# A change to a kernel

A Trainium2 kernel in Tile. Each change is traced through the code before it is run; then its result is given, and at the end why.

## The inputs

From the reference program:

~~~python
D_MODEL = 1024
BATCH = 1
SEQ = 512
DEPTH = 2
DEC_BATCH = 8
DEC_SEQ = 1
PAST_LEN = 4096
PAGE_SIZE = 128
D_INNER = D_MODEL
N_HEADS = 4
HEAD_DIM = D_INNER // N_HEADS
MCONV_W = 4
CCONV_W = 31
CHUNK = 64
N_SPLITS = 7
EPS = 1e-6
kernel_name = "hybrid_mlstm_conformer_conv_decode_step"
_first_inputs = setup_inputs
~~~

The reference program's inputs, by name, type and shape:

~~~text
x_prompt: float32 [1, 512, 1024]
x_sample: float32 [8, 1, 1024]
c_prompt: float32 [1, 1024]
c_sample: float32 [8, 1024]
state_mlstm_C: float32 [2, 8, 4, 256, 256]
state_mlstm_n: float32 [2, 8, 4, 256]
state_mlstm_m: float32 [2, 8, 4]
state_mlstm_conv: float32 [2, 8, 3, 1024]
state_conv: float32 [2, 8, 30, 1024]
w_ada: float32 [2, 1024, 3072]
b_ada: float32 [2, 3072]
norm_w: float32 [2, 1024]
w_in: float32 [2, 1024, 7168]
mconv_w: float32 [2, 4, 1024]
mconv_b: float32 [2, 1024]
w_q: float32 [2, 4, 256, 256]
w_k: float32 [2, 4, 256, 256]
w_v: float32 [2, 4, 256, 256]
w_gate: float32 [2, 3072, 8]
b_gate: float32 [2, 8]
gn_w: float32 [2, 1024]
skip: float32 [2, 1024]
w_br_m: float32 [2, 1024, 1024]
cconv_w: float32 [2, 31, 1024]
cconv_b: float32 [2, 1024]
cln_w: float32 [2, 1024]
cln_b: float32 [2, 1024]
w_br_c: float32 [2, 1024, 1024]
w_out: float32 [2, 1024, 1024]
final_norm_w: float32 [1024]
~~~

## The kernel

This version passes the check below.

~~~python
from contextlib import ExitStack
import numpy as np
import concourse.bacc as bacc
import concourse.bass as bass
import concourse.tile as tile
from concourse import mybir
from concourse.bass_utils import run_bass_kernel_spmd
from concourse.masks import make_identity
F32 = mybir.dt.float32
F32R = mybir.dt.float32r
I32 = mybir.dt.int32
AF = mybir.ActivationFunctionType
ALU = mybir.AluOpType
AX = mybir.AxisListType
PSUM = bass.MemoryType.PSUM
DRAM = bass.MemoryType.DRAM
L = 2
D = 1024
KT = D // 128
TP = 512
TS = 8
T = TP + TS
HT = T // 2
QT = T // 4
H = 4
DH = 256
V1 = DH + 1
W4 = 4
W31 = 31
S0 = 24
EPS = 1e-6
NEG = -1e30
NPAIR = 40
RAWB = 2
S8B = 3
WB = 3
T5B = 4
LOW = 1000
KO = 5
O_BADA = 0
O_NORM = 24
O_WG = 0
O_MCB = O_WG + 192
O_GN = O_MCB + 8
O_SKIP = O_GN + 8
O_CCB = O_SKIP + 8
O_CLW = O_CCB + 8
O_CLB = O_CLW + 8
O_MCW = O_CLB + 8
O_CCW = O_MCW + KT * W4
NV = O_CCW + KT * W31
PR_GAB = 0
PR_XM = 8
PR_ZM = 12
PR_GMB = 16
PR_ZC = 24
PR_GC = 28
PR_BRC = 32
PR_OUT = 36
def build(nc, tc, ctx, ap):
    def pool(name, bufs=1, **kw):
        return ctx.enter_context(tc.tile_pool(name=name, bufs=bufs, **kw))
    const = pool("const")
    big = pool("big")
    wts = pool("wts")
    s8 = pool("s8")
    tmp = pool("tmp")
    sml = pool("sml")
    psp = pool("psp", space=PSUM)
    dr = pool("dr", space=DRAM)
    v, s, g, te = nc.vector, nc.scalar, nc.gpsimd, nc.tensor
    ident = const.tile([128, 128], F32, name="ident")
    make_identity(nc, ident)
    sel32 = const.tile([128, 32], F32, name="sel32")
    selt = tmp.tile([128, 32], F32, tag="t520", bufs=T5B, name="selt")
    v.tensor_tensor(out=sel32, in0=ident[:, 0:32], in1=ident[:, 32:64], op=ALU.add)
    v.tensor_tensor(out=selt, in0=ident[:, 64:96], in1=ident[:, 96:128], op=ALU.add)
    v.tensor_tensor(out=sel32, in0=sel32, in1=selt, op=ALU.add)
    unused = const.tile([128, 1], F32, name="unused")
    v.tensor_reduce(out=unused, in_=sel32[:, 0:S0], op=ALU.add, axis=AX.X)
    ones = const.tile([128, 128], F32, name="ones")
    v.memset(ones, 1.0)
    selg = const.tile([128, 48], F32, name="selg")
    v.memset(selg, 0.0)
    v.tensor_copy(selg[:, 0:16].rearrange("p (i h) -> p i h", i=4),
                  sel32[:, 0:4].unsqueeze(1).to_broadcast([128, 4, 4]))
    v.tensor_copy(selg[:, 32:48].rearrange("p (i h) -> p i h", i=4),
                  sel32[:, 4:8].unsqueeze(1).to_broadcast([128, 4, 4]))
    selr = const.tile([48, 16], F32R, name="selr")
    v.memset(selr.bitcast(F32), 0.0)
    s.copy(selr[0:16], ident[0:16, 0:16])
    s.copy(selr[32:48], ident[0:16, 0:16])
    identr = const.tile([128, 128], F32R, name="identr")
    s.copy(identr, ident)
    mneg0 = tmp.tile([128, 128], F32, tag="t520", bufs=T5B, name="mneg0")
    g.memset(mneg0, 0.0)
    g.affine_select(out=mneg0, in_=mneg0, pattern=[[1, 128]], compare_op=ALU.is_ge,
                    fill=NEG, base=0, channel_multiplier=-1)
    mneg = const.tile([128, 128], F32R, name="mneg")
    s.copy(mneg, mneg0)
    mk = const.tile([16, TP], F32, name="mk")
    g.memset(mk, 1.0)
    mkv = mk.rearrange("p (b c) -> p b c", b=4)
    g.affine_select(out=mkv, in_=mkv, pattern=[[4, 4], [0, 128]], compare_op=ALU.is_gt,
                    fill=0.0, base=4, channel_multiplier=-1)
    fnw = const.tile([128, KT], F32, name="fnw")
    nc.sync.dma_start(fnw, ap["fnw"])
    zq = const.tile([128, KT * TS * TS + 32], F32, name="zq")
    v.memset(zq, 0.0)
    ur = const.tile([48, TP], F32R, name="ur")
    v.memset(ur.bitcast(F32), 0.0)
    vtok = const.tile([128, V1], F32, name="vtok")
    v.memset(vtok, 1.0)
    def pm(name, tag="m", bufs=3):
        return psp.tile([128, 512], F32, tag=tag, bufs=bufs, name=name)
    HALF = (slice(0, HT), slice(HT, T))
    def t520(name):
        return tmp.tile([128, T], F32, tag="t520", bufs=T5B, name=name)
    def rsqrt(vv, shape, tag):
        yi = sml.tile(shape, I32, tag="yi" + tag, bufs=1, name="yi")
        t = sml.tile(shape, F32, tag="yt" + tag, bufs=1, name="yt")
        y = yi.bitcast(F32)
        v.tensor_scalar(out=yi, in0=vv.bitcast(I32), scalar1=-0.5, scalar2=1597463007.0,
                        op0=ALU.mult, op1=ALU.add)
        for _ in range(3):
            v.tensor_tensor(out=t, in0=y, in1=y, op=ALU.mult)
            v.scalar_tensor_tensor(out=t, in0=t, scalar=-0.5, in1=vv, op0=ALU.mult, op1=ALU.mult)
            v.scalar_tensor_tensor(out=y, in0=t, scalar=1.5, in1=y, op0=ALU.add, op1=ALU.mult)
        return y
    def split_w(src, n, w=1024):
        out = []
        for i in range(n):
            sl = wts.tile([128, w], F32, tag="raw", bufs=RAWB, name="raw")
            nc.sync.dma_start(sl, src[:, i * w:(i + 1) * w])
            hi = wts.tile([128, w], F32R, tag="whi", bufs=WB, name="whi")
            lo = wts.tile([128, w], F32R, tag="wlo", bufs=WB, name="wlo")
            s.copy(hi, sl)
            g.tensor_tensor(out=lo, in0=sl, in1=hi.bitcast(F32), op=ALU.subtract)
            out.append((hi, lo))
        return out
    def dense(w, xh, xl, nk, evac):
        hi, lo = w
        for c in range(2):
            p = pm("pd", "d")
            n = 0
            for k in range(nk):
                ws = slice(k * 128, (k + 1) * 128)
                for a, b in ((hi, xh), (hi, xl), (lo, xh)):
                    mm = te.matmul(p[:, 0:HT], a[:, ws], b[:, k, HALF[c]], start=(n == 0), stop=(n == 3 * nk - 1))
                    n += 1
            evac(HALF[c], p[:, 0:HT])
        return mm
    def col_sums(acc, src, first, last):
        for j in range(4):
            te.matmul(acc[32 * j:32 * j + 32, 0:QT], ones[:, 0:32], src[:, j * QT:(j + 1) * QT],
                      start=first, stop=last)
    def col_bcast(src, name):
        ps = []
        for c in range(2):
            p = pm(name)
            for j in range(2):
                te.matmul(p[:, j * QT:(j + 1) * QT],
                          ident[:, 64 * c + 32 * j:64 * c + 32 * j + 1].to_broadcast([128, 128]), src,
                          start=True, stop=True)
            ps.append(p[:, 0:HT])
        return ps
    def sum_sq(x):
        acc = pm("rms")
        for k in range(KT):
            sq = t520("sq")
            s.activation(sq, x[:, k, :], AF.Square)
            col_sums(acc, sq, k == 0, k == KT - 1)
        return acc
    def rstd_of(acc):
        var = sml.tile([128, QT], F32, tag="var", bufs=1, name="var")
        v.tensor_scalar(out=var, in0=acc[:, 0:QT], scalar1=1.0 / D, scalar2=EPS, op0=ALU.mult, op1=ALU.add)
        return rsqrt(var, [128, QT], "q")
    cT = const.tile([128, KT, 32], F32, name="cT")
    v.memset(cT, 0.0)
    cin = tmp.tile([128, KT, 9], F32, tag="t520", bufs=T5B, name="cin")
    nc.sync.dma_start(cin, ap["cT"])
    s.activation(cT[:, :, 0:9], cin, AF.Silu)
    def dense_pair(w0, w1, xh, xl, evac0, evac1, hook):
        accs = []
        for i, w in enumerate((w0, w1)):
            for c in range(2):
                p = pm("pd", "d") if i == 0 else pm("pd", "cv", 2)
                accs.append((w, c, p, (evac0, evac1)[i]))
        def step(acc, k):
            (hi, lo), c, p, _ = acc
            ws = slice(k * 128, (k + 1) * 128)
            for i, (a, b) in enumerate(((hi, xh), (hi, xl), (lo, xh))):
                te.matmul(p[:, 0:HT], a[:, ws], b[:, k, HALF[c]], start=(k == 0 and i == 0),
                          stop=(k == KT - 1 and i == 2))
        for k in range(KO):
            for acc in accs:
                step(acc, k)
            hook(k)
        for acc in accs:
            for k in range(KO, KT):
                step(acc, k)
            acc[3](HALF[acc[1]], acc[2][:, 0:HT])
    def ada_start(l):
        avec = sml.tile([128, 32], F32, tag="avec", bufs=2, name="avec")
        nc.sync.dma_start(avec, ap["avec"][l])
        mod = sml.tile([128, 24, 9], F32, tag="mod", bufs=2, name="mod")
        sa = sml.tile([128, KT, 9], F32, tag="sa", bufs=2, name="sa")
        return avec, mod, sa
    def ada_load(l, c, tag):
        raw = big.tile([128, 4, 2, 512], F32, tag=tag, name="wada")
        for kp in range(0, 4, 2):
            nc.sync.dma_start(raw[:, kp:kp + 2], ap["w_ada"][l, c, kp:kp + 2].rearrange("a p k c -> p a k c"))
        return raw
    def ada_chunk(l, adas, c, tag, ps=("m", 3)):
        return ada_mul(adas, c, ada_load(l, c, tag), ps)
    def ada_mul(adas, c, raw, ps=("m", 3)):
        vec, mod, sa = adas
        acc = pm("ada", *ps)
        for k in range(KT):
            r = 32 * (k % 4)
            te.matmul(acc[r:r + 32, :], cT[:, k, :], raw[:, k // 2, k % 2, :], start=(k < 4), stop=(k >= 4))
        asb = t520("asb")
        s.copy(asb[:, 0:512], acc)
        def tail():
            pt = pm("adat", *ps)
            ks = slice(c * 4, c * 4 + 4)
            for i in range(4):
                te.matmul(pt[:, i * 9:i * 9 + 9], asb[:, i * 128:(i + 1) * 128], sel32[:, 0:9], start=True, stop=True)
            v.tensor_tensor(out=mod[:, ks, :], in0=pt[:, 0:36].rearrange("p (m r) -> p m r", r=9),
                            in1=vec[:, O_BADA + c * 4:O_BADA + c * 4 + 4].unsqueeze(2).to_broadcast([128, 4, 9]),
                            op=ALU.add)
            if c in (2, 3):
                o = (c - 2) * 4
                v.scalar_tensor_tensor(out=sa[:, o:o + 4, :], in0=mod[:, ks, :], scalar=1.0,
                                       in1=vec[:, O_NORM + o:O_NORM + o + 4].unsqueeze(2).to_broadcast([128, 4, 9]),
                                       op0=ALU.add, op1=ALU.mult)
        return tail
    def pcol(vec, o, k):
        return vec[:, o + k:o + k + 1]
    def split_act(hi, lo, src, eng=None):
        s.copy(hi, src)
        (eng or v).tensor_tensor(out=lo, in0=src, in1=hi.bitcast(F32), op=ALU.subtract)
    x = big.tile([128, KT, T], F32, tag="xc", name="x")
    for k in range(0, KT, 2):
        nc.sync.dma_start(x[:, k:k + 2], ap["x"][:, k:k + 2])
    acc = sum_sq(x)
    x_src = ap["x"]
    adas = ada_start(0)
    for l in range(L):
        avec, mod, sa = adas
        if l == 0:
            raws = [ada_load(l, 2, "q"), ada_load(l, 0, "v")]
        w01 = split_w(ap["wst"][l, PR_GAB], 2)
        rb = col_bcast(rstd_of(acc), "rb")
        if l == 0:
            raws += [ada_load(l, 3, "k"), ada_load(l, 1, "q")]
            for k in range(KT):
                for c in range(2):
                    v.tensor_tensor(out=x[:, k, HALF[c]], in0=x[:, k, HALF[c]], in1=rb[c], op=ALU.mult)
            for i in range(2):
                ada_mul(adas, 2 - 2 * i, raws[i], ("d", 3))()
        hh = big.tile([128, KT, T], F32R, tag="hh", name="hh")
        hl = big.tile([128, KT, T], F32R, tag="hl", name="hl")
        def norm_in(k):
            t = t520("hx")
            if l == 0:
                s.activation(hh[:, k, 0:TP], x[:, k, 0:TP], AF.Identity, scale=sa[:, k, 0:1], bias=mod[:, k, 0:1])
                v.tensor_scalar(out=t[:, 0:TP], in0=x[:, k, 0:TP], scalar1=sa[:, k, 0:1], scalar2=mod[:, k, 0:1],
                                op0=ALU.mult, op1=ALU.add)
                v.tensor_tensor(out=hl[:, k, 0:TP], in0=t[:, 0:TP], in1=hh.bitcast(F32)[:, k, 0:TP], op=ALU.subtract)
            else:
                for c in range(2):
                    v.scalar_tensor_tensor(out=t[:, HALF[c]], in0=x[:, k, HALF[c]], scalar=sa[:, k, 0:1], in1=rb[c],
                                           op0=ALU.mult, op1=ALU.mult)
                s.activation(hh[:, k, 0:TP], t[:, 0:TP], AF.Identity, bias=mod[:, k, 0:1])
                v.scalar_tensor_tensor(out=hl[:, k, 0:TP], in0=t[:, 0:TP], scalar=mod[:, k, 0:1],
                                       in1=hh.bitcast(F32)[:, k, 0:TP], op0=ALU.add, op1=ALU.subtract)
            if k % 4 == 0:
                ks = slice(k, k + 4)
                hs = sml.tile([128, 4, TS], F32, tag="hs", bufs=2, name="hs")
                v.tensor_tensor(out=hs, in0=x[:, ks, TP:T], in1=sa[:, ks, 1:9], op=ALU.mult)
                if l:
                    v.tensor_tensor(out=hs, in0=hs, in1=rb[1][:, HT - TS:HT].unsqueeze(1).to_broadcast([128, 4, TS]),
                                    op=ALU.mult)
                v.tensor_tensor(out=hs, in0=hs, in1=mod[:, ks, 1:9], op=ALU.add)
                split_act(hh[:, ks, TP:T], hl[:, ks, TP:T], hs)
        def hook(k):
            if l == 0 and k == 1:
                raws.append(ada_mul(adas, 3, raws[2], ("d", 3)))
            if l == 0 and k == 3:
                raws.pop()()
                ada_mul(adas, 1, raws[3])()
                for k in range(4, KT):
                    norm_in(k)
        for k in range(KT if l else 4):
            norm_in(k)
        filler = []
        def fill(n):
            with tc.high_priority(offset=-LOW):
                for _ in range(min(n, len(filler))):
                    filler.pop(0)()
        vec = sml.tile([128, NV], F32, tag="vec", bufs=1, name="vec")
        nc.sync.dma_start(vec, ap["vec"][l])
        rows = sml.tile([48, 9], F32, tag="rows", bufs=1, name="rows")
        nc.sync.dma_start(rows, ap["rows"][l])
        u = None
        utail = sml.tile([128, KT, W31 - 1], F32, tag="utail", name="utail")
        def conv31_sample(k):
            us = sml.tile([128, W31, TS], F32, tag="us", bufs=2, name="us")
            nc.sync.dma_start(us[:, 0:W31 - 1], ap["conv"][l, k])
            v.tensor_copy(us[:, W31 - 1], u[:, k, TP:T])
            nc.sync.dma_start(ap["o_conv_s"][l, k], us[:, 1:W31])
            pr = tmp.tile([128, W31, TS], F32, tag="t520", bufs=T5B, name="upr")
            cw = vec[:, O_CCW + k * W31:O_CCW + (k + 1) * W31]
            v.tensor_tensor(out=pr, in0=us, in1=cw.unsqueeze(2).to_broadcast([128, W31, TS]), op=ALU.mult)
            v.tensor_reduce(out=u[:, k, TP:T], in_=pr.rearrange("p w b -> p b w"), op=ALU.add, axis=AX.X)
            v.tensor_scalar(out=u[:, k, TP:T], in0=u[:, k, TP:T], scalar1=pcol(vec, O_CCB, k), scalar2=None,
                            op0=ALU.add)
        def conv31_tasks(k):
            acc = []
            def wcol(sft):
                o = O_CCW + k * W31 + W31 - 1 - sft
                return vec[:, o:o + 1]
            def first():
                acc.extend(psp.tile([128, TP], F32, tag="cv", bufs=2, name="cv") for _ in range(2))
                v.tensor_scalar(out=acc[0], in0=u[:, k, 0:TP], scalar1=wcol(0), scalar2=pcol(vec, O_CCB, k),
                                op0=ALU.mult, op1=ALU.add)
            def second():
                v.memset(acc[1][:, 0:2], 0.0)
                v.tensor_scalar(out=acc[1][:, 2:TP], in0=u[:, k, 0:TP - 2], scalar1=wcol(2), scalar2=None,
                                op0=ALU.mult)
            def tap(a, sft):
                v.scalar_tensor_tensor(out=acc[a][:, sft:TP], in0=u[:, k, 0:TP - sft], scalar=wcol(sft),
                                       in1=acc[a][:, sft:TP], op0=ALU.mult, op1=ALU.add)
            def last():
                o = t520("co")
                v.scalar_tensor_tensor(out=o[:, 1:TP], in0=u[:, k, 0:TP - 1], scalar=wcol(1),
                                       in1=acc[1][:, 1:TP], op0=ALU.mult, op1=ALU.add)
                v.tensor_copy(u[:, k, 0:1], acc[0][:, 0:1])
                v.tensor_tensor(out=u[:, k, 1:TP], in0=acc[0][:, 1:TP], in1=o[:, 1:TP], op=ALU.add)
            return [first, second] + [lambda sft=sft: tap(1 - sft % 2, sft) for sft in range(3, W31)] + [last]
        def gab(k, raw=False, w=None):
            wb, wa = w or split_w(ap["wst"][l, PR_GAB + k], 2)
            sg = t520("sg")
            def evb(c, p):
                if raw:
                    s.copy(sg[:, c], p)
                else:
                    s.activation(sg[:, c], p, AF.Sigmoid)
            def eva(c, p):
                v.tensor_tensor(out=u[:, k, c], in0=p, in1=sg[:, c], op=ALU.mult)
            mm = None
            if w:
                dense_pair(wb, wa, hh, hl, evb, eva, hook)
            else:
                dense(wb, hh, hl, KT, evb)
                if raw:
                    s.activation(sg, sg, AF.Sigmoid)
                mm = dense(wa, hh, hl, KT, eva)
            g.tensor_copy(utail[:, k, :], u[:, k, TP - W31 + 1:TP])
            conv31_sample(k)
            filler.extend(conv31_tasks(k))
            if k == KT - 1:
                nc.sync.dma_start(ap["o_conv_p"][l], utail)
            return mm
        mtail = sml.tile([128, KT, W4 - 1], F32, tag="mtail", name="mtail")
        def proj(w, src, dst, h, sc):
            for m in range(2):
                wm = tuple(a[:, m * 256:(m + 1) * 256] for a in w)
                if sc is None:
                    dense(wm, src[:, 0], src[:, 1], 2, lambda c, p: s.copy(dst[:, 2 * h + m, c], p))
                else:
                    dense(wm, src[:, 0], src[:, 1], 2,
                          lambda c, p: s.activation(dst[:, 2 * h + m, c], p, AF.Copy, scale=sc))
        def do_xm(h):
            ws = split_w(ap["wst"][l, PR_XM + h], 2)
            xm = s8.tile([128, 2, T], F32, tag="s4", bufs=2, name="xm")
            xms = s8.tile([128, 2, 2, T], F32R, tag="s8", bufs=S8B, name="xms")
            acs = sml.tile([128, 2, TS], F32, tag="acs", bufs=2, name="acs")
            for j in range(2):
                k = 2 * h + j
                def ev(c, p):
                    s.copy(xm[:, j, c], p)
                    s.copy(xms[:, 0, j, c], p)
                dense(ws[j], hh, hl, KT, ev)
                v.tensor_tensor(out=xms[:, 1, j], in0=xm[:, j], in1=xms.bitcast(F32)[:, 0, j], op=ALU.subtract)
                g.tensor_copy(mtail[:, k, :], xm[:, j, TP - W4 + 1:TP])
                cw = O_MCW + k * W4
                ac = pm("ac")
                s.activation(ac, xm[:, j, 0:TP], AF.Copy, scale=vec[:, cw + 3:cw + 4])
                for sft in range(1, W4):
                    v.scalar_tensor_tensor(out=ac[:, sft:TP], in0=xm[:, j, 0:TP - sft],
                                           scalar=vec[:, cw + 3 - sft:cw + 4 - sft], in1=ac[:, sft:TP],
                                           op0=ALU.mult, op1=ALU.add)
                s.activation(xc[:, k, 0:TP], ac, AF.Silu, bias=pcol(vec, O_MCB, k))
            xw = sml.tile([128, 2, W4, TS], F32, tag="xw", bufs=2, name="xw")
            nc.sync.dma_start(xw[:, :, 0:W4 - 1], ap["mconv"][l, h])
            v.tensor_copy(xw[:, :, W4 - 1], xm[:, :, TP:T])
            nc.sync.dma_start(ap["o_mconv_s"][l, h], xw[:, :, 1:W4])
            xp = sml.tile([128, 2, W4, TS], F32, tag="xp", bufs=2, name="xp")
            cw = vec[:, O_MCW + 2 * h * W4:O_MCW + (2 * h + 2) * W4].rearrange("p (j w) -> p j w", j=2)
            v.tensor_tensor(out=xp, in0=xw, in1=cw.unsqueeze(3).to_broadcast([128, 2, W4, TS]), op=ALU.mult)
            v.tensor_reduce(out=acs, in_=xp.rearrange("p j w b -> p j b w"), op=ALU.add, axis=AX.X)
            for j in range(2):
                s.activation(xc[:, 2 * h + j, TP:T], acs[:, j], AF.Silu, bias=pcol(vec, O_MCB, 2 * h + j))
            return xms
        def do_v(h, xms):
            proj(split_w(ap["wqkv"][l, h][:, 1024:1536], 1, 512)[0], xms, vv, h, None)
        def do_qk(h):
            w = split_w(ap["wqkv"][l, h][:, 0:1024], 1)[0]
            xcs = s8.tile([128, 2, 2, T], F32R, tag="s8", bufs=S8B, name="xcs")
            for j in range(2):
                k = 2 * h + j
                s.copy(xcs[:, 0, j], xc[:, k, :])
                v.tensor_tensor(out=xcs[:, 1, j], in0=xc[:, k, :], in1=xcs.bitcast(F32)[:, 0, j], op=ALU.subtract)
                g.tensor_scalar(out=xc[:, k, :], in0=xc[:, k, :], scalar1=pcol(vec, O_SKIP, k), scalar2=1.0,
                                op0=ALU.mult, op1=ALU.mult)
            proj(tuple(a[:, 0:512] for a in w), xcs, q, h, None)
            proj(tuple(a[:, 512:1024] for a in w), xcs, kk, h, DH ** -0.5)
        u = big.tile([128, KT, T], F32, tag="u", name="u")
        gab(0, w=w01)
        if l == 0:
            gtails = [ada_chunk(l, adas, 4, "v"), ada_chunk(l, adas, 5, "k")]
        for tail in gtails:
            tail()
        xc = big.tile([128, KT, T], F32, tag="xc", name="xc")
        q = big.tile([128, KT, T], F32, tag="q", name="q")
        kk = big.tile([128, KT, T], F32, tag="k", name="kk")
        vv = big.tile([128, KT, T], F32, tag="v", name="vv")
        xms = {0: do_xm(0)}
        for h in range(H):
            if h + 1 < H:
                xms[h + 1] = do_xm(h + 1)
            else:
                gab(1)
            fill(10)
            do_v(h, xms.pop(h))
            do_qk(h)
            fill(8)
        nc.sync.dma_start(ap["o_mconv_p"][l], mtail)
        gsb = t520("gsb")
        g4 = s8.tile([48, 4, T], F32, tag="s8", bufs=S8B, name="g4")
        gif, ge, gw, logf = (g4[:, i, :] for i in range(4))
        sxt = s8.tile([48, 2 * T], F32, tag="s4", bufs=2, name="sxt")
        st = sxt[:, 0:TP]
        v.memset(st[0:32], 0.0)
        xe = sxt[0:4, T:T + 384].rearrange("p (a b c) -> p a b c", a=3, b=4)
        v.memset(xe, 0.0)
        srcs = [(t, k) for t in range(3) for k in range(KT)]
        for c in HALF:
            pg = pm("pg")
            for r in range(6):
                for j in range(4):
                    t, k = srcs[r * 4 + j]
                    o = O_WG + (t * 8 + k) * 8
                    te.matmul(pg[32 * j:32 * j + 32, 0:HT], vec[:, o:o + 32], (q, kk, vv)[t][:, k, c],
                              start=(r == 0), stop=(r == 5))
            s.copy(gsb[:, c], pg[:, 0:HT])
            pf = pm("pf")
            te.matmul(pf[0:48, 0:HT], selg, gsb[:, c], start=True, stop=True)
            s.activation(gif[0:48, c], pf[0:48, 0:HT], AF.Identity, bias=rows[:, 0:1])
        s.activation(ge[32:48], gif[32:48], AF.Abs)
        s.activation(ge[32:48], ge[32:48], AF.Exp, scale=-1.0)
        v.tensor_scalar(out=gw[32:48], in0=ge[32:48], scalar1=1.0, scalar2=None, op0=ALU.add)
        v.scalar_tensor_tensor(out=ge[32:48], in0=gw[32:48], scalar=-1.0, in1=ge[32:48],
                               op0=ALU.add, op1=ALU.subtract)
        s.activation(gw[32:48], gw[32:48], AF.Ln)
        v.tensor_tensor(out=gw[32:48], in0=gw[32:48], in1=ge[32:48], op=ALU.subtract)
        v.scalar_tensor_tensor(out=logf[0:16], in0=gif[32:48], scalar=0.0, in1=gw[32:48],
                               op0=ALU.min, op1=ALU.subtract)
        gi = gif[0:16]
        lf = logf[0:16]
        gF = gw[0:16, 0:TP]
        gm = ge[0:16, 0:TP]
        v.tensor_tensor_scan(out=gF, data0=mk, data1=lf[:, 0:TP], initial=0.0, op0=ALU.mult, op1=ALU.add)
        v.tensor_tensor_scan(out=gm, data0=lf[:, 0:TP], data1=gi[:, 0:TP], initial=0.0, op0=ALU.add, op1=ALU.max)
        nc.sync.dma_start(ap["o_m_p"][l], gm[0:4, TP - 1:TP])
        v.tensor_tensor(out=st[0:16], in0=gi[:, 0:TP], in1=gF, op=ALU.subtract)
        v.tensor_copy(st[32:48], gm)
        v.tensor_tensor(out=gF, in0=gF, in1=gm, op=ALU.subtract)
        v.tensor_copy(ur[0:16], gF)
        v.tensor_tensor(out=ur[32:48], in0=gF, in1=ur.bitcast(F32)[0:16], op=ALU.subtract)
        lms = sml.tile([16, TS], F32, name="lms")
        mn = sml.tile([16, TS], F32, name="mn")
        v.tensor_tensor(out=lms, in0=lf[:, TP:T], in1=rows[0:16, 1:9], op=ALU.add)
        v.tensor_tensor(out=mn, in0=lms, in1=gi[:, TP:T], op=ALU.max)
        nc.sync.dma_start(ap["o_m_s"][l], mn[0:4])
        sx = sml.tile([16, 3, TS], F32, name="sx")
        v.tensor_tensor(out=sx[:, 0], in0=lms, in1=mn, op=ALU.subtract)
        v.tensor_tensor(out=sx[:, 1], in0=gi[:, TP:T], in1=mn, op=ALU.subtract)
        v.tensor_scalar(out=sx[:, 2], in0=mn, scalar1=-1.0, scalar2=None, op0=ALU.mult)
        s.activation(sx, sx, AF.Exp)
        for hh_ in range(4):
            v.tensor_scalar(out=xe[:, :, hh_, S0:32], in0=sx[0:4], scalar1=ident[0:4, hh_:hh_ + 1],
                            scalar2=None, op0=ALU.mult)
        mm = gab(2, raw=True)
        pt = pm("pst")
        with tc.issue_after(mm.ins):
            for b in range(4):
                te.transpose(pt[:, b * 48:(b + 1) * 48], st[:, b * 128:(b + 1) * 128], ident[0:48, 0:48])
        stT = sml.tile([128, 4, 48], F32, name="stT")
        v.tensor_copy(stT, pt[:, 0:192].rearrange("p (b r) -> p b r", b=4))
        en = sml.tile([128, 4, 4], F32, name="en")
        s.activation(en, stT[:, :, 32:36], AF.Exp, scale=-1.0)
        psc = pm("psc")
        te.matmul(psc[:, 0:256], ones[0:4, :], xe[:, 0:2].rearrange("p a b c -> p (a b c)"), start=True, stop=True)
        for i in range(3):
            te.matmul(psc[:, 256 + 2 * i:258 + 2 * i], xe[:, i].rearrange("p b c -> p (b c)"), ones[0:4, 0:2],
                      start=True, stop=True)
        bc = sml.tile([128, 2, 4, TS], F32, name="bc")
        v.tensor_copy(bc, psc[:, 0:256].rearrange("p (a h c) -> p a h c", a=2, h=4)[:, :, :, S0:32])
        sp = sml.tile([128, 3], F32, name="sp")
        v.tensor_copy(sp, psc[:, 256:262].rearrange("p (a r) -> p a r", r=2)[:, :, 0])
        v.tensor_tensor(out=sp[:, 2:3], in0=sp[:, 2:3], in1=unused, op=ALU.add)
        pv_ = pm("pvt")
        for j in range(2):
            for h in range(H):
                te.matmul(pv_[32 * h:32 * h + 32, j * 128:(j + 1) * 128], vv[:, 2 * h + j, T - 32:T], ident,
                          start=True, stop=True)
        prod = tmp.tile([128, KT, 32], F32, tag="t520", bufs=T5B, name="prod")
        v.tensor_tensor(out=prod, in0=q[:, :, T - 32:T], in1=kk[:, :, T - 32:T], op=ALU.mult)
        for j in range(2):
            for h in range(H):
                te.matmul(pv_[32 * h:32 * h + 32, 256:258], prod[:, 2 * h + j, :], ones[:, 0:2],
                          start=(j == 0), stop=(j == 1))
        v.tensor_copy(vtok[:, 0:DH], pv_[:, 0:DH])
        qk = sml.tile([128, 1], F32, name="qk")
        v.tensor_copy(qk, pv_[:, 256:257])
        vsc = dr.tile([TS, H, V1], F32, name="vsc", tag="vsc", bufs=2)
        for h in range(H):
            nc.sync.dma_start(vsc[:, h, :], vtok[32 * h + S0:32 * h + 32, :])
        zz = zq[:, S0:S0 + KT * TS * TS].rearrange("p (k b c) -> p k b c", k=KT, b=TS)
        zdiag = bass.AP(zz.tensor, zz.offset, [zz.ap[0], [TS * TS, KT], [TS + 1, TS]])
        v.tensor_copy(zdiag, q[:, :, TP:T])
        wsk = sml.tile([128, H, 2, TS], F32, name="wsk")
        v.tensor_tensor(out=wsk, in0=kk[:, :, TP:T].rearrange("p (h j) b -> p h j b", h=H),
                        in1=bc[:, 1].unsqueeze(2).to_broadcast([128, H, 2, TS]), op=ALU.mult)
        qc = sml.tile([128, V1], F32, name="qc")
        def sample(b):
            cb = s8.tile([128, KT, V1], F32, tag="s8", bufs=S8B, name="cb")
            nc.sync.dma_start(cb, ap["C0"][l, b])
            vb = s8.tile([128, H, V1], F32, tag="s4", bufs=2, name="vb")
            nc.sync.dma_start(vb.rearrange("p h c -> p (h c)"),
                              vsc[b].rearrange("h c -> (h c)").partition_broadcast(128))
            p = pm("pqc")
            for j in range(2):
                for h in range(H):
                    k = 2 * h + j
                    o = (k * TS + b) * TS
                    te.matmul(p[32 * h:32 * h + 32, 0:V1], zq[:, o:o + 32], cb[:, k, :],
                              start=(j == 0), stop=(j == 1))
            if b == 0:
                v.tensor_copy(qc, p[:, 0:V1])
            else:
                v.tensor_tensor(out=qc, in0=qc, in1=p[:, 0:V1], op=ALU.add)
            for h in range(H):
                s.activation(cb[:, 2 * h:2 * h + 2, :], cb[:, 2 * h:2 * h + 2, :], AF.Copy,
                             scale=bc[:, 0, h, b:b + 1])
                for j in range(2):
                    v.scalar_tensor_tensor(out=cb[:, 2 * h + j, :], in0=vb[:, h, :], scalar=wsk[:, h, j, b:b + 1],
                                           in1=cb[:, 2 * h + j, :], op0=ALU.mult, op1=ALU.add)
            nc.sync.dma_start(ap["o_C_s"][l, b], cb)
        NG = 4 * H + 1
        hvs = [kk[:, 2 * h:2 * h + 2, :].rearrange("p a c -> p (a c)")[:, 0:4 * V1].rearrange(
            "p (a c) -> p a c", a=4) for h in range(H)]
        mv = sml.tile([128, NG, 2], F32, name="mv")
        dn = sml.tile([128, NG], F32, name="dn")
        scl = sml.tile([128, 2, NG], F32, name="scl")
        def stats(o, src, enx):
            n = src.shape[1]
            for a in range(n):
                bs = sml.tile([128, 6], F32, tag="bst", bufs=2, name="bst")
                v.bn_stats(bs, src[:, a, 0:DH])
                v.bn_aggr(mv[:, o + a], bs)
            den = src[:, :, DH]
            v.scalar_tensor_tensor(out=dn[:, o:o + n], in0=den, scalar=-1.0, in1=enx, op0=ALU.mult, op1=ALU.max)
            v.tensor_tensor(out=dn[:, o:o + n], in0=dn[:, o:o + n], in1=den, op=ALU.max)
        def norm_scales():
            v.tensor_scalar(out=dn, in0=dn, scalar1=1e21, scalar2=EPS ** 0.5, op0=ALU.min, op1=ALU.mult)
            v.tensor_tensor(out=dn, in0=dn, in1=dn, op=ALU.mult)
            v.tensor_tensor(out=dn, in0=dn, in1=mv[:, :, 1], op=ALU.add)
            y = rsqrt(dn, [128, NG], "g")
            v.tensor_copy(scl[:, 0], y)
            v.scalar_tensor_tensor(out=scl[:, 1], in0=mv[:, :, 0], scalar=-1.0, in1=y, op0=ALU.mult, op1=ALU.mult)
        def normalise(o, src):
            for a in range(src.shape[1]):
                g.tensor_scalar(out=src[:, a, 0:DH], in0=src[:, a, 0:DH], scalar1=scl[:, 0, o + a:o + a + 1],
                                scalar2=scl[:, 1, o + a:o + a + 1], op0=ALU.mult, op1=ALU.add)
        NB = [TP - 128 * i for i in range(4)]
        OB = [0, 512, 896, 1152]
        def mlstm(h):
            v1 = tmp.tile([128, 4, V1], F32, tag="v1", bufs=1, name="v1")
            g.memset(v1[:, :, DH:V1], 1.0)
            P = tmp.tile([128, 1280], F32, tag="P", bufs=1, name="P")
            ws = sml.tile([128, 4], F32, tag="wsl", bufs=2, name="wsl")
            for i in range(4):
                n, t0 = NB[i], 128 * i
                pu = pm("pu")
                p = pm("pds")
                r = 4 * i + h
                te.matmul(pu[:, 0:n], selr[:, r:r + 1].to_broadcast([48, 128]), ur[:, t0:TP],
                          start=True, stop=False)
                te.matmul(pu[:, 0:128], identr, mneg, start=False, stop=True)
                for j in range(2):
                    te.matmul(p[:, 0:n], kk[:, 2 * h + j, t0:t0 + 128], q[:, 2 * h + j, t0:TP],
                              start=(j == 0), stop=(j == 1))
                dd = t520("dd")
                s.activation(dd[:, 0:n], pu[:, 0:n], AF.Exp, bias=stT[:, i, r:r + 1])
                v.tensor_tensor(out=P[:, OB[i]:OB[i] + n], in0=dd[:, 0:n], in1=p[:, 0:n], op=ALU.mult)
                v.tensor_copy(ws[:, i:i + 1], dd[:, n - 1:n])
            def tok_major(src, a):
                p = pm("ptok")
                for b in range(2):
                    for j in range(2):
                        o = (b * 2 + j) * 128
                        t0 = (2 * a + b) * 128
                        te.transpose(p[:, o:o + 128], src[:, 2 * h + j, t0:t0 + 128], ident)
                return p
            for a in range(2):
                p = tok_major(vv, a)
                s.copy(v1[:, 2 * a:2 * a + 2, 0:DH], p.rearrange("p (b c) -> p b c", b=2))
            kw = []
            for a in range(2):
                p = tok_major(kk, a)
                kt = tmp.tile([128, 2, DH], F32, tag="t520", bufs=T5B, name="kw")
                for b in range(2):
                    s.activation(kt[:, b, :], p[:, b * 256:(b + 1) * 256], AF.Copy,
                                 scale=ws[:, 2 * a + b:2 * a + b + 1])
                    kw.append(kt[:, b, :])
            hv = hvs[h]
            for lb in range(4):
                p = pm("ppv")
                for i in range(lb + 1):
                    o = OB[i] + (lb - i) * 128
                    te.matmul(p[:, 0:V1], P[:, o:o + 128], v1[:, i, :], start=(i == 0), stop=(i == lb))
                s.copy(hv[:, lb], p[:, 0:V1])
            for j in range(2):
                p = pm("pcf")
                for i in range(4):
                    te.matmul(p[:, 0:V1], kw[i][:, j * 128:(j + 1) * 128], v1[:, i, :],
                              start=(i == 0), stop=(i == 3))
                cf = tmp.tile([128, V1], F32, tag="t520", bufs=T5B, name="cf")
                s.copy(cf, p[:, 0:V1])
                nc.sync.dma_start(ap["o_C_p"][l, h, :, j], cf)
            stats(4 * h, hv, en[:, :, h])
        def mlstm_out(h):
            hv = hvs[h]
            for j in range(2):
                pt = pm("pth")
                for a in range(4):
                    te.transpose(pt[:, a * 128:(a + 1) * 128], hv[:, a, j * 128:(j + 1) * 128], ident)
                xs = xc[:, 2 * h + j, 0:TP]
                v.scalar_tensor_tensor(out=xs, in0=pt, scalar=pcol(vec, O_GN, 2 * h + j), in1=xs,
                                       op0=ALU.mult, op1=ALU.add)
        for h in range(H):
            mlstm(h)
            sample(2 * h)
            sample(2 * h + 1)
            if h:
                gab(h + 2)
            fill(16)
        s1 = sml.tile([128, 1], F32, name="s1")
        v.tensor_tensor(out=s1, in0=sp[:, 1:2], in1=qk, op=ALU.mult)
        nt = tmp.tile([128, V1], F32, tag="t520", bufs=T5B, name="nt")
        v.tensor_scalar(out=nt, in0=vtok, scalar1=s1, scalar2=None, op0=ALU.mult)
        v.scalar_tensor_tensor(out=nt, in0=qc, scalar=sp[:, 0:1], in1=nt, op0=ALU.mult, op1=ALU.add)
        hn = nt.unsqueeze(1)
        stats(4 * H, hn, sp[:, 2:3])
        norm_scales()
        normalise(4 * H, hn)
        pt = pm("pths")
        for j in range(2):
            te.transpose(pt[:, j * 128:(j + 1) * 128], hn[:, 0, j * 128:(j + 1) * 128], ident)
        hsm = sml.tile([128, H, 2, TS], F32, name="hsm")
        for j in range(2):
            v.tensor_tensor(
                out=hsm[:, :, j, :],
                in0=pt[:, j * 128:(j + 1) * 128].rearrange("p (h c) -> p h c", h=H)[:, :, S0:32],
                in1=vec[:, O_GN:O_GN + 8].rearrange("p (h j) -> p h j", j=2)[:, :, j:j + 1].to_broadcast(
                    [128, H, TS]), op=ALU.mult)
        v.tensor_tensor(out=xc[:, :, TP:T], in0=xc[:, :, TP:T], in1=hsm.rearrange("p h j b -> p (h j) b"),
                        op=ALU.add)
        gab(6)
        for h in range(H):
            normalise(4 * h, hvs[h])
        for h in range(H):
            mlstm_out(h)
        gab(7)
        hmh = big.tile([128, KT, T], F32R, tag="q", name="hmh")
        hml = big.tile([128, KT, T], F32R, tag="k", name="hml")
        for m0 in range(0, KT, 2):
            ws = split_w(ap["wst"][l, PR_ZM + m0 // 2], 2)
            for j in range(2):
                m = m0 + j
                sz = t520("sz")
                dense(ws[j], hh, hl, KT, lambda c, p: s.activation(sz[:, c], p, AF.Silu))
                v.tensor_tensor(out=xc[:, m, :], in0=xc[:, m, :], in1=sz, op=ALU.mult)
                split_act(hmh[:, m, :], hml[:, m, :], xc[:, m, :])
                fill(10)
        def layer_norm():
            acc = pm("lnm")
            for k in range(KT):
                col_sums(acc, u[:, k, :], k == 0, k == KT - 1)
            mean = sml.tile([128, QT], F32, tag="mean", bufs=1, name="mean")
            v.tensor_scalar(out=mean, in0=acc[:, 0:QT], scalar1=1.0 / D, scalar2=None, op0=ALU.mult)
            mb = col_bcast(mean, "mb")
            acc = pm("lnv")
            for k in range(KT):
                for c in range(2):
                    v.tensor_tensor(out=u[:, k, HALF[c]], in0=u[:, k, HALF[c]], in1=mb[c], op=ALU.subtract)
                sq = t520("lsq")
                s.activation(sq, u[:, k, :], AF.Square)
                col_sums(acc, sq, k == 0, k == KT - 1)
            rb = col_bcast(rstd_of(acc), "lrb")
            for k in range(KT):
                for c in range(2):
                    v.scalar_tensor_tensor(out=u[:, k, HALF[c]], in0=u[:, k, HALF[c]], scalar=pcol(vec, O_CLW, k),
                                           in1=rb[c], op0=ALU.mult, op1=ALU.mult)
                s.activation(u[:, k, :], u[:, k, :], AF.Silu, bias=pcol(vec, O_CLB, k))
        mrg = big.tile([128, KT, T], F32, tag="v", name="mrg")
        for m in range(KT):
            wg, wb = split_w(ap["wst"][l, PR_GMB + m], 2)
            sg = t520("sgm")
            dense(wg, hh, hl, KT, lambda c, p: s.activation(sg[:, c], p, AF.Sigmoid))
            dense(wb, hmh, hml, KT,
                  lambda c, p: v.tensor_tensor(out=mrg[:, m, c], in0=p, in1=sg[:, c], op=ALU.mult))
            fill(16)
        sgc = big.tile([128, KT, T], F32, tag="k", name="sgc")
        for m0 in range(0, KT, 2):
            ws = split_w(ap["wst"][l, PR_GC + m0 // 2], 2)
            for j in range(2):
                mm = dense(ws[j], hh, hl, KT, lambda c, p: s.activation(sgc[:, m0 + j, c], p, AF.Sigmoid))
            fill(16)
            if m0 == 2:
                fill(1000)
                with tc.issue_after(mm.ins):
                    layer_norm()
        zh = big.tile([128, KT, T], F32R, tag="xc", name="zh")
        zl = big.tile([128, KT, T], F32R, tag="q", name="zl")
        for m0 in range(0, KT, 2):
            ws = split_w(ap["wst"][l, PR_ZC + m0 // 2], 2)
            for j in range(2):
                m = m0 + j
                sz = t520("szc")
                dense(ws[j], hh, hl, KT, lambda c, p: s.activation(sz[:, c], p, AF.Silu))
                v.tensor_tensor(out=u[:, m, :], in0=u[:, m, :], in1=sz, op=ALU.mult)
                split_act(zh[:, m, :], zl[:, m, :], u[:, m, :])
        mh = big.tile([128, KT, T], F32R, tag="hh", name="mh")
        ml = big.tile([128, KT, T], F32R, tag="hl", name="ml")
        for m0 in range(0, KT, 2):
            ws = split_w(ap["wst"][l, PR_BRC + m0 // 2], 2)
            for j in range(2):
                m = m0 + j
                t = t520("yc")
                dense(ws[j], zh, zl, KT,
                      lambda c, p: v.tensor_tensor(out=t[:, c], in0=p, in1=sgc[:, m, c], op=ALU.mult))
                v.tensor_tensor(out=mrg[:, m, :], in0=mrg[:, m, :], in1=t, op=ALU.add)
                split_act(mh[:, m, :], ml[:, m, :], mrg[:, m, :])
        x = big.tile([128, KT, T], F32, tag="xc", name="xr")
        if l + 1 < L:
            xd = dr.tile([128, KT, T], F32, name="xd")
            adas = ada_start(l + 1)
        acc = pm("rmsn")
        for m0 in range(0, KT, 2):
            ws = split_w(ap["wst"][l, PR_OUT + m0 // 2], 2)
            for j in range(2):
                m = m0 + j
                xo = t520("xo")
                nc.sync.dma_start(xo, x_src[:, m, :])
                gate = mod[:, 16 + m, 0:1]
                ts_ = sml.tile([128, TS], F32, tag="ots", bufs=2, name="ots")
                def ev(c, p):
                    n = HT if c is HALF[0] else HT - TS
                    v.scalar_tensor_tensor(out=x[:, m, c.start:c.start + n], in0=p[:, 0:n], scalar=gate,
                                           in1=xo[:, c.start:c.start + n], op0=ALU.mult, op1=ALU.add)
                    if n < HT:
                        v.tensor_tensor(out=ts_, in0=p[:, n:HT], in1=mod[:, 16 + m, 1:9], op=ALU.mult)
                        v.tensor_tensor(out=x[:, m, TP:T], in0=ts_, in1=xo[:, TP:T], op=ALU.add)
                dense(ws[j], mh, ml, KT, ev)
                if l + 1 < L:
                    nc.sync.dma_start(xd[:, m, :], x[:, m, :])
                sq = t520("sqo")
                s.activation(sq, x[:, m, :], AF.Square)
                col_sums(acc, sq, m == 0, m == KT - 1)
            if l + 1 < L and m0 in (4, 6):
                tail()
            if l + 1 < L and m0 in (2, 4):
                tail = ada_chunk(l + 1, adas, *((2, "q"), (3, "v"))[m0 // 4])
        if l + 1 < L:
            tails = [ada_chunk(l + 1, adas, 0, "k"), ada_chunk(l + 1, adas, 1, "u")]
            for tail in tails:
                tail()
            gtails = [ada_chunk(l + 1, adas, 4, "q"), ada_chunk(l + 1, adas, 5, "v")]
            x_src = xd
    rb = col_bcast(rstd_of(acc), "frb")
    for k in range(KT):
        for c in range(2):
            v.scalar_tensor_tensor(out=x[:, k, HALF[c]], in0=x[:, k, HALF[c]], scalar=fnw[:, k:k + 1], in1=rb[c],
                                   op0=ALU.mult, op1=ALU.mult)
        nc.sync.dma_start(ap["o_y"][:, k, :], x[:, k, :])
OUTS = {
    "o_y": (128, KT, T),
    "o_C_p": (L, H, 128, 2, V1),
    "o_m_p": (L, H, 1),
    "o_mconv_p": (L, 128, KT, W4 - 1),
    "o_conv_p": (L, 128, KT, W31 - 1),
    "o_C_s": (L, TS, 128, KT, V1),
    "o_m_s": (L, H, TS),
    "o_mconv_s": (L, H, 128, 2, W4 - 1, TS),
    "o_conv_s": (L, KT, 128, W31 - 1, TS),
}
def lay_out(i):
    i = {k: np.asarray(a) for k, a in i.items()}
    c = np.ascontiguousarray
    def feat(a):
        return c(np.moveaxis(a.reshape(a.shape[:-1] + (KT, 128)), -1, 0))
    def vecs(a):
        return np.moveaxis(a.reshape(L, -1, 128), 2, 1)
    def blocks(w):
        n = w.shape[2] // 128
        return np.transpose(w.reshape(L, KT, 128, n, 128), (0, 3, 2, 1, 4)).reshape(L, n, 128, 1024)
    x = np.concatenate([i["x_prompt"][0], i["x_sample"][:, 0]], axis=0)
    cc = np.concatenate([i["c_prompt"], i["c_sample"]], axis=0)
    win = blocks(i["w_in"])
    xm, zm, ga, gb, zc, gm, gc = [win[:, 8 * n:8 * n + 8] for n in range(7)]
    brm, brc, out = (blocks(i[n]) for n in ("w_br_m", "w_br_c", "w_out"))
    def inter(a, b):
        return np.stack([a, b], axis=2).reshape(L, 16, 128, 1024)
    st = np.concatenate([inter(gb, ga), xm, zm, inter(gm, brm), zc, gc, brc, out], axis=1)
    st = np.transpose(st.reshape(L, NPAIR, 2, 128, 1024), (0, 1, 3, 2, 4)).reshape(L, NPAIR, 128, 2048)
    wqkv = np.stack([i["w_q"], i["w_k"], i["w_v"]], axis=2)
    wqkv = wqkv.reshape(L, H, 3, 2, 128, 2, 128)
    wqkv = np.transpose(wqkv, (0, 1, 4, 2, 5, 3, 6)).reshape(L, H, 128, 1536)
    w_ada = i["w_ada"].reshape(L, 4, 2, 128, 6, 512)
    w_ada = np.transpose(w_ada, (0, 4, 1, 3, 2, 5))
    wg = np.transpose(i["w_gate"].reshape(L, 24, 128, 8), (0, 2, 1, 3)).reshape(L, 128, 192)
    def taps(a, w):
        return np.transpose(a.reshape(L, w, KT, 128), (0, 3, 2, 1)).reshape(L, 128, KT * w)
    avec = np.concatenate([vecs(i["b_ada"]), vecs(i["norm_w"])], axis=2)
    vec = np.concatenate([wg, vecs(i["mconv_b"]), vecs(i["gn_w"]),
                          vecs(i["skip"]), vecs(i["cconv_b"]), vecs(i["cln_w"]), vecs(i["cln_b"]),
                          taps(i["mconv_w"], W4), taps(i["cconv_w"], W31)], axis=2)
    rows = np.zeros((L, 48, 9), np.float32)
    rows[:, 0:16, 0] = np.tile(i["b_gate"][:, 0:4], (1, 4))
    rows[:, 32:48, 0] = np.tile(i["b_gate"][:, 4:8], (1, 4))
    rows[:, 0:16, 1:9] = np.tile(np.swapaxes(i["state_mlstm_m"], 1, 2), (1, 4, 1))
    C0 = np.concatenate([i["state_mlstm_C"], i["state_mlstm_n"][..., None]], axis=-1)
    C0 = np.transpose(C0.reshape(L, TS, H, 2, 128, V1), (0, 1, 4, 2, 3, 5)).reshape(L, TS, 128, KT, V1)
    conv = np.transpose(i["state_conv"].reshape(L, TS, W31 - 1, KT, 128), (0, 3, 4, 2, 1))
    mconv = np.transpose(i["state_mlstm_conv"].reshape(L, TS, W4 - 1, H, 2, 128), (0, 3, 5, 4, 2, 1))
    r = {"x": np.moveaxis(feat(x), 1, 2), "cT": np.moveaxis(feat(cc), 1, 2),
         "w_ada": w_ada, "vec": vec, "avec": avec, "rows": rows, "fnw": np.ascontiguousarray(i["final_norm_w"].reshape(KT, 128).T),
         "wst": st, "wqkv": wqkv, "C0": C0, "conv": conv, "mconv": mconv}
    return {k: c(a) for k, a in r.items()}
def take_out(r):
    y = np.transpose(r["o_y"], (2, 1, 0)).reshape(T, D)
    cp = np.swapaxes(r["o_C_p"], 2, 3).reshape(L, 1, H, DH, V1)
    cs = np.transpose(r["o_C_s"].reshape(L, TS, 128, H, 2, V1), (0, 1, 3, 4, 2, 5)).reshape(L, TS, H, DH, V1)
    mcp = np.transpose(r["o_mconv_p"], (0, 3, 2, 1)).reshape(L, 1, W4 - 1, D)
    ccp = np.transpose(r["o_conv_p"], (0, 3, 2, 1)).reshape(L, 1, W31 - 1, D)
    mcs = np.transpose(r["o_mconv_s"], (0, 5, 4, 1, 3, 2)).reshape(L, TS, W4 - 1, D)
    ccs = np.transpose(r["o_conv_s"], (0, 4, 3, 1, 2)).reshape(L, TS, W31 - 1, D)
    outs = (y[None, 0:TP], y[TP:T, None],
            cp[..., 0:DH], cp[..., DH], r["o_m_p"].reshape(L, 1, H), mcp, ccp,
            cs[..., 0:DH], cs[..., DH], np.swapaxes(r["o_m_s"], 1, 2), mcs, ccs)
    return tuple(np.ascontiguousarray(o) for o in outs)
def kernel(**inputs):
    arrays = lay_out(inputs)
    nc = bacc.Bacc("TRN2", target_bir_lowering=False, num_devices=1, dynamic_dma_scratch_size=1024)
    ap = {n: nc.dram_tensor(n, a.shape, mybir.dt.from_np(a.dtype), kind="ExternalInput").ap()
          for n, a in arrays.items()}
    for n, shape in OUTS.items():
        ap[n] = nc.dram_tensor(n, shape, F32, kind="ExternalOutput").ap()
    with tile.TileContext(nc, schedule_with_timeline_sim=True) as tc, ExitStack() as ctx:
        build(nc, tc, ctx, ap)
    r = run_bass_kernel_spmd(nc, [arrays], core_ids=[0])
    return take_out(r.results[0])
~~~

## The check

Each version is built for the chip and then run in the instruction-level simulator with its race detector on. The run must end, and the outputs must be finite and agree with the reference within bounds. A version can fail by a data race, a semaphore race, a deadlock, NaN or inf, wrong values, a read of memory that it has not written, or a refusal by the build. The simulator fills memory that was never written with NaN and refuses most reads of bytes that still belong to an earlier tile. Tile gives a tile its slot at its first write; tiles of one tag take their slots in the order in which the code first writes them, while other ready work may be reordered; a deadlock over slots is found when the kernel is built.

## Change 1, to the kernel above

~~~diff
--- before.py
+++ after.py
@@ -206,10 +206,14 @@
         mod = sml.tile([128, 24, 9], F32, tag="mod", bufs=2, name="mod")
         sa = sml.tile([128, KT, 9], F32, tag="sa", bufs=2, name="sa")
         return avec, mod, sa
+    def ada_tile(tag):
+        return big.tile([128, 4, 2, 512], F32, tag=tag, name="wada")
+    def ada_half(l, c, raw, kp):
+        nc.sync.dma_start(raw[:, kp:kp + 2], ap["w_ada"][l, c, kp:kp + 2].rearrange("a p k c -> p a k c"))
     def ada_load(l, c, tag):
-        raw = big.tile([128, 4, 2, 512], F32, tag=tag, name="wada")
+        raw = ada_tile(tag)
         for kp in range(0, 4, 2):
-            nc.sync.dma_start(raw[:, kp:kp + 2], ap["w_ada"][l, c, kp:kp + 2].rearrange("a p k c -> p a k c"))
+            ada_half(l, c, raw, kp)
         return raw
     def ada_chunk(l, adas, c, tag, ps=("m", 3)):
         return ada_mul(adas, c, ada_load(l, c, tag), ps)
@@ -421,6 +425,8 @@
         gab(0, w=w01)
         if l == 0:
             gtails = [ada_chunk(l, adas, 4, "v"), ada_chunk(l, adas, 5, "k")]
+        else:
+            gtails.append(ada_mul(adas, *raws.pop(0)))
         for tail in gtails:
             tail()
         xc = big.tile([128, KT, T], F32, tag="xc", name="xc")
@@ -760,6 +766,7 @@
         if l + 1 < L:
             xd = dr.tile([128, KT, T], F32, name="xd")
             adas = ada_start(l + 1)
+            raws = [(2, ada_load(l + 1, 2, "u"))]
         acc = pm("rmsn")
         for m0 in range(0, KT, 2):
             ws = split_w(ap["wst"][l, PR_OUT + m0 // 2], 2)
@@ -776,21 +783,25 @@
                     if n < HT:
                         v.tensor_tensor(out=ts_, in0=p[:, n:HT], in1=mod[:, 16 + m, 1:9], op=ALU.mult)
                         v.tensor_tensor(out=x[:, m, TP:T], in0=ts_, in1=xo[:, TP:T], op=ALU.add)
-                dense(ws[j], mh, ml, KT, ev)
+                mm = dense(ws[j], mh, ml, KT, ev)
                 if l + 1 < L:
+                    if m % 2 == 0:
+                        raws.append(((3, 0, 1, 4)[m // 2], ada_tile("qkvu"[m // 2])))
+                    with tc.issue_after(mm.ins):
+                        ada_half(l + 1, *raws[-1], m % 2 * 2)
                     nc.sync.dma_start(xd[:, m, :], x[:, m, :])
                 sq = t520("sqo")
                 s.activation(sq, x[:, m, :], AF.Square)
                 col_sums(acc, sq, m == 0, m == KT - 1)
-            if l + 1 < L and m0 in (4, 6):
+            if l + 1 < L and m0 < 4:
+                tail = ada_mul(adas, *raws.pop(0))
+            if l + 1 < L and 0 < m0 < 6:
                 tail()
-            if l + 1 < L and m0 in (2, 4):
-                tail = ada_chunk(l + 1, adas, *((2, "q"), (3, "v"))[m0 // 4])
         if l + 1 < L:
-            tails = [ada_chunk(l + 1, adas, 0, "k"), ada_chunk(l + 1, adas, 1, "u")]
-            for tail in tails:
+            for tail in [ada_mul(adas, *raws.pop(0)) for _ in range(2)]:
                 tail()
-            gtails = [ada_chunk(l + 1, adas, 4, "q"), ada_chunk(l + 1, adas, 5, "v")]
+            raws.append((5, ada_load(l + 1, 5, "q")))
+            gtails = [ada_mul(adas, *raws.pop(0))]
             x_src = xd
     rb = col_bcast(rstd_of(acc), "frb")
     for k in range(KT):
~~~

### Trace

1. The hunks in order.
 - H1 splits `ada_load` into `ada_tile` (a `big` tile of [128,4,2,512] F32 under a given tag) and `ada_half` (one sync DMA of `raw[:, kp:kp+2]`).
 - H2, layer 1 only: after `gab(0)`, `gtails.append(ada_mul(adas, *raws.pop(0)))`. It touches PSUM tag "m" and one `t520` slot.
 - H3, end of layer 0: `raws = [(2, ada_load(l + 1, 2, "u"))]`, tag "u".
 - H4, inside the output loop: even `m` appends chunk 3, 0, 1 or 4 on tags "q", "k", "v", "u". Each `m` loads one half under `tc.issue_after(mm.ins)`. The conditions for `ada_mul` and `tail()` change, and so does their order.
 - H5, after the loop: two `ada_mul` with their tails, a load of chunk 5 into "q", and `gtails` for one chunk.

2. H1: does the split alter what is loaded? `ada_load` still calls `ada_half(l, c, raw, kp)` for kp = 0 and 2. Destination and source slices are unchanged, so layer 0's loads are as before.

3. H4 loads, by hand.
 - m=0: `raws.append((3, tile "q"))`, then `ada_half(1, 3, raw, 0)`, since `m % 2 * 2` is 0.
 - m=1: no append, `raws[-1]` is still chunk 3, and kp=2.
 - m=2,3 load chunk 0 into "k". m=4,5 load chunk 1 into "v". m=6,7 load chunk 4 into "u".
 Every tile receives both halves, and kp:kp+2 stays within 4. `raws[-1]` is always the entry just appended, because pops come after both `j` trips. The load side closes.

4. Does `tc.issue_after(mm.ins)` form a bad order? `dense` returns its last matmul, which is on TensorE, while the traced DMA is issued by `nc.sync`. The block adds edges only for instructions on the engine of `ins`, so these loads get no edge from it. Their data dependencies on the tile and on its slot remain. No cycle arises here.

5. Slots of `big`.
 - "u": the old `u` is last read in the zc loop by `split_act(zh..., zl..., u...)`, before chunk 2's load. Chunk 4 (m=6) needs chunk 2's matmuls done, and those are issued at m0=0.
 - "q": `zl` is last read in the BRC loop. Chunk 3 follows, and chunk 5 follows chunk 3's matmuls at m0=2.
 - "k": `sgc` is last read in the BRC loop. "v": `mrg` likewise, by `split_act(mh..., ml..., mrg...)`.
 - Layer 1: the new `u` waits for chunk 4's matmuls, issued at the end of layer 0. The new `q` is written in `do_qk`, after chunk 5's `ada_mul` in H2.
 No tile waits on one written later in the code, so no slot cycle appears.

6. Pops, in order. m0=0 pops chunk 2 and m0=2 pops chunk 3. After the loop two pops take 0 and 1. Then chunk 5 is appended and the next pop takes chunk 4. H2's pop in layer 1 takes chunk 5. All six chunks therefore get their matmuls and an `asb` copy. In layer 0, `hook` used the older `raws` list, and its pushed tail was popped at k=3. In layer 1 both branches of `hook` need `l == 0`, so it cannot disturb the list.

7. Tails, in order. The changed lines are `if l + 1 < L and m0 < 4: tail = ada_mul(adas, *raws.pop(0))`, followed by `if l + 1 < L and 0 < m0 < 6: tail()`.
 - m0=0: `tail` becomes chunk 2's closure T2. The second condition is false, so T2 is not called.
 - m0=2: `tail` is first reassigned to chunk 3's closure T3. Then `tail()` runs T3.
 - m0=4: no reassignment, and `tail()` runs T3 a second time.
 - m0=6: neither condition holds.
 Is T2 kept anywhere else? `tail` is its only name. The list after the loop holds only the tails of 0 and 1, so T2 is never called. In the old code the call stood before the assignment, so T2 ran at m0=4 and T3 at m0=6. The swap loses T2.

8. What T2 would have written: with c=2, `ks` is 8:12, so `mod[:, 8:12, :]`. Since `c in (2, 3)` with o=0, it also writes `sa[:, 0:4, :]`. T3 writes `mod[:, 12:16]` and `sa[:, 4:8]`, twice with the same values. Does any other line write `sa[:, 0:4]` of layer 1? `ada_start` only creates the tile, and the tails of 0, 1, 4 and 5 skip the `sa` branch. Nothing does.

9. Who reads it? Layer 1 takes `avec, mod, sa = adas` and calls `norm_in(k)` for k = 0..7. At k=0 it issues `v.scalar_tensor_tensor(out=t[:, HALF[c]], in0=x[...], scalar=sa[:, k, 0:1], ...)` and then `in1=sa[:, ks, 1:9]` with ks 0:4. Both read columns that have no writer. T3 gave the tile its slot, so the tile itself exists.

10. Could those bytes hold layer 0's scales? `sa` has `bufs=2` under its own tag. Layer 0's `sa` holds one slot and is read throughout layer 0's `norm_in`. It may be free by the time of T3's write. If layer 1's tile takes the other slot, the bytes were never written and hold the NaN fill. If it takes the freed slot, they still belong to the earlier tile. Either way the read is of bytes that this tile never wrote. With the NaN fill, if the read were let through, the NaN would then pass through `t`, `hh` and every dense product.

11. Remaining places.
 - PSUM "m": `acc` "rmsn" holds one of three, and `ada` and `adat` take the others in turn. After the loop two `ada` accumulators are each drained by `s.copy(asb..., acc)` before their tails.
 - `t520`: T3's `asb` is held from m0=2 to m0=4, one of four slots, while `xo` and `sqo` pass through the rest. No deadlock follows.
 - Gates: chunks 4 and 5 write `mod[:, 16:24]` before layer 1's output loop.

12. Weighing. Loads, slots and pops close. The lost T2 is certain on every schedule. Its first effect is layer 1's reads of `sa[:, 0:4, :]` in `norm_in`, never written, and any NaN could come only as a consequence of those reads. The forecast is a failure by a read of unwritten memory, with NaN as the second way it could be reported.

Verdict before the run: it reads memory that it has not written, or goes out of bounds (chance of passing: 2 in 100).

### Result

The version read memory that it had not written, or went out of bounds.

~~~text
RuntimeError: Attempt to read data for sbuf tensor sa_6746 (id: 521) accessed memory that's uninitialized
~~~

## Trying a fix

Step 7 found the fault: the swapped order drops chunk 2's closure. Steps 8 and 9 tie it to the named tensor, `sa_6746` (id 521): layer 1's `sa[:, 0:4, :]` has no writer before `norm_in` reads it. The call must come before the reassignment.

~~~diff
--- before.py
+++ after.py
@@ -794,8 +794,8 @@
                 s.activation(sq, x[:, m, :], AF.Square)
                 col_sums(acc, sq, m == 0, m == KT - 1)
+            if l + 1 < L and 0 < m0 < 6:
+                tail()
             if l + 1 < L and m0 < 4:
                 tail = ada_mul(adas, *raws.pop(0))
-            if l + 1 < L and 0 < m0 < 6:
-                tail()
         if l + 1 < L:
             for tail in [ada_mul(adas, *raws.pop(0)) for _ in range(2)]:
~~~

Chunk 2's tail now runs at m0=2 before chunk 3 replaces it, and chunk 3's runs at m0=4, so both halves of `sa` are written. The pops are unchanged. One pending `asb` still occupies one of four `t520` slots, and three "m" slots suffice. The remaining risk is a fault in layer 1 that the early stop hid, such as chunk 5's late use of "q"; its matmuls precede `do_qk`, so this weighs little. Chance of passing: 93 in 100.

The patched version passed the check.

The pass confirms that both tails now run before layer 1 reads `sa`, and that the early stop hid no second fault that the check can find; the patched version was not run on a chip. The patch cures the fault: the missing write happens, and the early loads and their tags are kept. No other place needs mending. "One pending `asb`" does not hold everywhere: after the loop, `for _ in range(2)` leaves two pending before their tails, and in layer 1 those of chunks 4 and 5 are both pending before `for tail in gtails`. The pass covers both places.

## Why change 1 failed

The rule is that a VectorE instruction's read of SBUF bytes that nobody has written, as here, is refused. It comes from the check, and the missing writer follows from the code. Before the change the call stood ahead of the assignment, so each closure ran before its name was rebound. A chip would be harmed too: half of layer 1's feature blocks would be scaled by whatever bytes lay there. Not run.

The trace in hindsight. Step 7 decided it by running m0 = 0, 2, 4 and 6 by hand. Step 8 turned that into a missing write, and step 9 found the reader. Recounted, the pops give chunks 2, 3, 0, 1, 4, 5, as step 6 has them.

The result settles the doubt in step 10: the bytes counted as uninitialized rather than as another tile's. Since the program was built and began to run, it also bears out that no slot deadlock was found, as steps 5 and 11 held. The patched version keeps the same loads, tags and slot counts.

To carry over. When a deferred closure is kept in a single variable and the call and the reassignment change places, run each loop trip by hand and check that every closure is called before its name is rebound; then look for the sole writer among those lost.
